# A change to a kernel

A Trainium2 kernel in raw Bass. Each change is traced through the code before it is run; then its result is given, and at the end why.

## The inputs

From the reference program:

~~~python
D_MODEL = 1024
BATCH = 1
SEQ = 2048
DEPTH = 1
DEC_BATCH = 8
DEC_SEQ = 4
PAST_LEN = 16384
PAGE_SIZE = 128
W_A = D_MODEL // 2
HGRN_EXPAND = 128
H_A = W_A // HGRN_EXPAND
DK = HGRN_EXPAND
DV = W_A // H_A
CHUNK = 32
W_B = D_MODEL // 2
POOL_WINDOWS = (2, 4, 8, 16)
N_POOL_GROUPS = len(POOL_WINDOWS)
G_B = W_B // N_POOL_GROUPS
POOL_BUF = max(POOL_WINDOWS) - 1
D_IN = 4 * W_A + 2 * W_B + 2 * D_MODEL
EPS = 1e-6
kernel_name = 'hgrn2_pool_gated_hybrid_step'
_drawn_inputs = setup_inputs
def setup_inputs(seed: int = 0) -> dict:
    key = jax.random.key(seed)
    ks = jax.random.split(key, 14)
    nrm = lambda k, s: jax.random.normal(k, s, jnp.float32)
    return {
        'x_prompt': nrm(ks[0], (BATCH, SEQ, D_MODEL)),
        'x_sample': nrm(ks[1], (DEC_BATCH, DEC_SEQ, D_MODEL)),
        'state_hgrn': 0.5 * nrm(ks[2], (DEPTH, DEC_BATCH, H_A, DK, DV)),
        'state_pool': nrm(ks[3], (DEPTH, DEC_BATCH, POOL_BUF, W_B)),
        'norm_g': 1.0 + 0.02 * nrm(ks[4], (DEPTH, D_MODEL)),
        'w_in': nrm(ks[5], (DEPTH, D_MODEL, D_IN)) * D_MODEL ** -0.5,
        'lb_logits': 0.1 * nrm(ks[6], (DEPTH + 1, W_A)),
        'hgrn_norm_g': 1.0 + 0.02 * nrm(ks[7], (DEPTH, DV)),
        'w_proj_a': nrm(ks[8], (DEPTH, W_A, D_MODEL)) * W_A ** -0.5,
        'w_pool': nrm(ks[9], (DEPTH, N_POOL_GROUPS, G_B, G_B)) * G_B ** -0.5,
        'pool_scale': 1.0 + 0.1 * nrm(ks[10], (DEPTH, W_B)),
        'w_proj_b': nrm(ks[11], (DEPTH, W_B, D_MODEL)) * W_B ** -0.5,
        'w_out': nrm(ks[12], (DEPTH, D_MODEL, D_MODEL)) * D_MODEL ** -0.5,
        'final_norm_g': 1.0 + 0.02 * nrm(ks[13], (D_MODEL,)),
    }
def setup_inputs(seed=0):
    import zlib
    import numpy as np
    out = dict(_drawn_inputs(seed))
    spreads = {}
    factors = {}
    for name, (base, spread) in spreads.items():
        noise = np.random.default_rng([zlib.crc32(name.encode()), seed]).standard_normal(out[name].shape)
        drawn = base * np.exp(spread * noise) if base else spread * noise
        out[name] = __import__('jax').numpy.asarray(drawn.astype(out[name].dtype))
    for name, factor in factors.items():
        out[name] = (out[name] * factor).astype(out[name].dtype)
    return out
~~~

## The kernel

This version passes the check below. Parts that the changes do not touch are left out, as marked.

~~~python
from contextlib import ExitStack
import numpy as np
import concourse.bass as bass
from concourse import mybir
F32 = mybir.dt.float32
F32R = mybir.dt.float32r
U32 = mybir.dt.uint32
ALU = mybir.AluOpType
ACT = mybir.ActivationFunctionType
P = 128
D = 1024
KD = D // P
SEQ = 2048
NB, NT = 8, 4
SAMPLE = NB * NT
T = 416
TILES = (SEQ + SAMPLE) // T
H = 4
G = 4
CHUNK = 32
NG = 3
PT = T - SAMPLE
BUF = 15
WINDOWS = (2, 4, 8, 16)
# ... lines 25 to 40 left out
SLOT = {u: s for s, u in enumerate(UNITS)}
# ... lines 42 to 45 left out
ACC = {a: n for n, a in enumerate(ACCS)}
# ... lines 47 to 61 left out
        if _s == 4 * _h + 9:
            B5_USES.append(("o", _h))
    if _s == XNORM:
        B4_USES.append(("xssq", 0))
B5_USES.append(("yssq", 0))
C_NG, C_GN, C_PS, C_FG, C_LB = 0, 8, 9, 13, 21
# ... lines 68 to 74 stand in the diff
KJ = 4
DQ, DG, DR0, DR1, DK, C_FAC = 0, 4, 5, 8, 10, 14
POOL_OUT = 3
RC_FIRST = G + 1
YNORM = 4
def step_kernel(nc, xT, w_all, consts, w_pool, s_in, buf_in, yT, sp_out, pp_out, ss_out, ps_out):
    with ExitStack() as ctx:
        start = (int(nc.sbuf_base) + 63) // 64 * 64
        top = [start]
        def put(name, shape, dt=F32, at=None, parts=P):
            size = 4 * int(np.prod(shape))
            if at is None:
                at = top[0]
                top[0] += (size + 31) // 32 * 32
            return nc.alloc_sbuf_tensor_at(name, [parts, *shape], dt, offset=at)
        def region(size):
            at = top[0]
            top[0] += (size + 31) // 32 * 32
            return at
        B = 4 * T
        BS = (B + 255) // 256 * 256
# ... lines 96 to 101 left out
        h_at = region(2 * KD * BS)
        hhi = [put(f"hhi{k}", [T], F32R, h_at + k * BS) for k in range(KD)]
        hlo = [put(f"hlo{k}", [T], F32R, h_at + (KD + k) * BS) for k in range(KD)]
        pads = [h_at + k * BS + B for k in range(2 * KD)]
        def pad(name, shape):
            assert 4 * int(np.prod(shape)) <= BS - B
            return put(name, shape, F32, pads.pop())
        y_at = region(2 * KD * BS)
# ... lines 110 to 112 left out
        r1 = region(16 * B)
        mhi = [put(f"mhi{k}", [T], F32R, r1 + k * B) for k in range(KD)]
        mlo = [put(f"mlo{k}", [T], F32R, r1 + (KD + k) * B) for k in range(KD)]
        r2 = region(KD * B)
        xin = put("xin", [KD, T], F32, r2)
        own = region(2 * B)
        hg = [r1 + i * B for i in range(16)] + [r2 + i * B for i in range(8)] + [own, own + B]
        names = ["b", "d", "dl", "e1", "e2", "e4", "e30", "e31", "q20", "q21", "ga0", "ga1", "ga2", "os",
                 "osq", "rst", "og0", "og1", "sf0", "sf1", "qf0", "qf1", "kin0", "kin1", "vt", "logf"]
        buf = {n: put("h_" + n, [T], F32, at) for n, at in zip(names, hg)}
# ... lines 123 to 127 left out
        q2 = [buf["q20"], buf["q21"]]
# ... lines 129 to 132 left out
        r3 = region(10 * B + 128)
        gA = [put(f"gA{i}", [T], F32, r3 + a * B) for i, a in enumerate((0, 2, 4))]
        gB = [put(f"gB{i}", [T], F32, r3 + a * B) for i, a in enumerate((1, 3, 5))]
        mA = [put(f"mA{i}", [T], F32, r3 + (6 + i) * B) for i in range(2)]
        mB = [put(f"mB{i}", [T], F32, r3 + (8 + i) * B) for i in range(2)]
        s_all = put("s_all", [4, P], F32, r3)
        h0 = [put(f"h0_{k}", [T], F32, r3 + k * B) for k in range(KD)]
        bg_own = region(B)
        bg = [put("bg0", [T], F32, bg_own), put("bg1", [T], F32, r3 + 4 * B), put("bg2", [T], F32, r3 + 5 * B)]
        pa = put("pa", [BUF + T], F32, r3 + 6 * B)
        pb = put("pb", [BUF + T], F32, r3 + 6 * B + 1728)
        pooled = [put(f"pooled{i}", [T], F32, r3 + 6 * B + 3456 + i * B) for i in range(2)]
        h32 = [put(f"h32_{i}", [T], F32, r3 + (4 + i) * B) for i in range(2)]
        ysq = [put(f"ysq{i}", [T], F32, r3 + i * B) for i in range(2)]
        yacc = put("yacc", [T], F32, r3 + 6 * B)
        yrs = put("yrs", [T], F32, r3 + 8 * B)
        xsq_at = region(2 * B)
        xsq = [put(f"xsq{i}", [T], F32, xsq_at + i * B) for i in range(2)]
        xacc_at = region(B)
        xacc = put("xacc", [T], F32, xacc_at)
        sqh_at = region(B)
        sqh = put("sqh", [T], F32R, sqh_at)
        sql = {n: put(f"sql_{n}", [T], F32R, at) for n, at in (("head", hg[names.index("osq")]), ("x", xacc_at),
                                                               ("y", r3 + 6 * B))}
        xrs = xsq[0]
        xr_at = region(KD * B)
# ... lines 159 to 168 stand in the diff
        qr0 = put("qr0", [NG, 3, CHUNK])
        qr1 = put("qr1", [NG, 2, CHUNK])
        kj4 = put("kj4", [NG, 4, CHUNK])
        q4 = [put(f"q4_{i}", [NG, 4, CHUNK]) for i in range(2)]
        wph, wplo = put("wph", [G, P], F32R, kj_at), put("wplo", [G, P], F32R, kj_at + 4 * G * P)
        assert kj_at + 8 * G * P <= top[0]
        pooled_hi = [put(f"pooled_hi{i}", [T], F32R, hg[names.index(n)]) for i, n in enumerate(("e1", "e2"))]
        pooled_lo = [put(f"pooled_lo{i}", [T], F32R, hg[names.index(n)]) for i, n in enumerate(("e4", "e30"))]
# ... lines 177 to 180 left out
        ats = pad("ats", [SAMPLE])
# ... lines 182 to 184 left out
        exts_size = 4 * G * NB * (BUF + NT)
        pas_size = 4 * NB * (BUF + NT)
        exts = put("exts", [G, NB, BUF + NT], F32, xsq_at)
        pas = put("pas", [NB, BUF + NT], F32, xsq_at + exts_size)
        pbs = put("pbs", [NB, BUF + NT], F32, xsq_at + exts_size + pas_size)
        assert exts_size + 2 * pas_size <= 3 * B
        wpl = put("wpl", [G, P])
        cst = pad("cst", [C_N])
        smask = put("smask", [T])
        smask_s = pad("smask_s", [SAMPLE])
# ... lines 195 to 200 stand in the diff
        lb = pad("lb", [8, H])
        eps_t = pad("eps_t", [1])
        rc = put("rc", [G, BUF])
        ptmp = pad("ptmp", [BUF])
        assert top[0] <= nc.sbuf_usable_end, (top[0], nc.sbuf_usable_end)
        lb0, oml, noml = lb[:, 0], lb[:, 1], lb[:, 2]
        Z = [ctx.enter_context(nc.psum_tensor(f"Z{i}", [P, 512], F32)) for i in range(NZ)]
        B4, B5, B6, B7 = [ctx.enter_context(nc.psum_tensor(f"B{i}", [P, 512], F32)) for i in range(4, 8)]
        def sem(name):
            return ctx.enter_context(nc.semaphore(name))
        w_landed = [sem(f"w_landed{i}") for i in range(RAW)]
        w0_landed = [sem(f"w0_landed{i}") for i in range(EARLY - RAW)]
        x0_landed = [sem(f"x0_landed{i}") for i in range(4)]
        xin_landed, xres_landed, cst_landed = sem("xin_landed"), sem("xres_landed"), sem("cst_landed")
        wpl_landed = sem("wpl_landed")
        s0_landed, buf_landed = [sem(f"s0_landed{i}") for i in range(2)], sem("buf_landed")
        y_stored, snew_stored, ends_stored = sem("y_stored"), sem("snew_stored"), sem("ends_stored")
        acc_done, tv_done, tk_done, sc_done = sem("acc_done"), sem("tv_done"), sem("tk_done"), sem("sc_done")
        p_done, o_done, ssq_done, mix_done = sem("p_done"), sem("o_done"), sem("ssq_done"), sem("mix_done")
        xssq_done, yssq_done = sem("xssq_done"), sem("yssq_done")
        whi_made, sq_made, sg_made, sb_made = sem("whi_made"), sem("sq_made"), sem("sg_made"), sem("sb_made")
        logf_made, exp_made, osq_made, rst_made = sem("logf_made"), sem("exp_made"), sem("osq_made"), sem("rst_made")
        xsq_made, xrs_made, hhi_made = sem("xsq_made"), sem("xrs_made"), sem("hhi_made")
        yhi_made, mhi_made, ysq_made, yrs_made = sem("yhi_made"), sem("mhi_made"), sem("ysq_made"), sem("yrs_made")
        lbe_made = sem("lbe_made")
        wlo_made, kin_made, b_made, d_made = sem("wlo_made"), sem("kin_made"), sem("b_made"), sem("d_made")
        q_made, s_made, s0_copied, og_made = sem("q_made"), sem("s_made"), sem("s0_copied"), sem("og_made")
        t1_made, ylo_made, rc_used, pooled_made = sem("t1_made"), sem("ylo_made"), sem("rc_used"), sem("pooled_made")
        hist_kept, ybm_made, mlo_made = sem("hist_kept"), sem("ybm_made"), sem("mlo_made")
        h32_made, hlo_made, y_made, vms_made = sem("h32_made"), sem("hlo_made"), sem("y_made"), sem("vms_made")
        lb_made, zeroed, ptmp_made = sem("lb_made"), sem("zeroed"), sem("ptmp_made")
        wph_made, wplo_made, pmh_made, pml_made = sem("wph_made"), sem("wplo_made"), sem("pmh_made"), sem("pml_made")
        x0_summed, gained, scaled = sem("x0_summed"), sem("gained"), sem("scaled")
        kj_made, dq_made, ktm_made, vtm_made = sem("kj_made"), sem("dq_made"), sem("ktm_made"), sem("vtm_made")
        ssplit, xsplit, ysplit = sem("ssplit"), sem("xsplit"), sem("ysplit")
# ... lines 236 to 241 stand in the diff
        def first(t):
            return isinstance(t, int) and t == 0
        def rows(g, j):
            r = 3 - j if g == 1 else j
            return slice(r * CHUNK, (r + 1) * CHUNK)
        def nth(t, per, i):
            return t * per + (i + 1)
# ... lines 249 to 269 left out
        def s_value(t, last, h, i):
            return t * 4 * H + h * (NG + NB if last else 4) + i + 1
        def p_value(t, last, h, i):
            return t * H + h * (3 if last else 1) + i + 1
        def win_value(t, last, g, level, sample=False):
# ... lines 275 to 280 left out
        def _(sp):
# ... lines 282 to 294 left out
            def tile(t, last):
                for s in range(NU):
# ... lines 297 to 305 left out
                    if s == 6 and last:
                        sp.wait_ge(ysplit, t)
                        sp.dma_start(s0[0][:], s_in[0]).then_inc(s0_landed[0], 16)
                        sp.wait_ge(h32_made, (TILES - 1) * KD)
                        sp.dma_start(exts[:, :, :, 0:BUF], buf_in).then_inc(buf_landed, 16)
                    if s == 14 and last:
                        sp.wait_ge(y_stored, 16 * (TILES - 1))
                        sp.dma_start(s0[1][:], s_in[1]).then_inc(s0_landed[1], 16)
                    if last and s in (15, 19, 23, 27):
                        h = (s - 15) // 4
                        sp.wait_ge(s_made, s_value(t, last, h, NG + NB - 1))
                        sp.dma_start(ss_out[h], snew[min(h, 1)][:]).then_inc(snew_stored, 16)
                        if h < 2:
                            sp.wait_ge(o_done, nth(t, H, h))
                            sp.dma_start(s0[h][:], s_in[h + 2]).then_inc(s0_landed[h], 16)
# ... lines 321 to 326 left out
                if last:
                    sp.dma_start(sp_out, carry[:]).then_inc(ends_stored, 16)
                    sp.wait_ge(ybm_made, nth(t, G, G - 1))
                    sp.dma_start(pp_out, ext[:, :, PT:PT + BUF]).then_inc(ends_stored, 16)
                    sp.dma_start(ps_out, exts[:, :, :, NT:NT + BUF]).then_inc(ends_stored, 16)
                    parts = [(POOL_OUT, POOL_OUT + 2), (0, 2), (POOL_OUT + 2, KD - 1), (KD - 1, KD), (2, POOL_OUT)]
                    for lo, hi in parts:
                        if hi <= POOL_OUT:
                            sp.wait_ge(y_made_pool, hi)
                        else:
                            sp.wait_ge(y_made, t * KD + hi - POOL_OUT)
                        sp.dma_start(yT[t, :, lo:hi, :], xres[:, lo:hi, :]).then_inc(y_stored, 16)
# ... lines 339 to 349 left out
        def _(pe):
# ... lines 351 to 355 left out
            def small(t, last, s):
                for h in range(H):
                    base = 4 * h
                    if s == base + 12:
# ... lines 360 to 362 left out
                    if s == base + 6:
# ... lines 364 to 366 left out
                        elif last:
                            pe.wait_ge(s_made, s_value(t, last, h - 1, NG + NB - 1))
                        else:
                            pe.wait_ge(s_made, s_value(t, last, h - 1, 3))
                        transposes(B6, vt, tv_done, vt)
                    if s == base + 7:
# ... lines 373 to 377 left out
                        else:
                            pe.wait_ge(ktm_made, nth(t, H, h - 1))
                        transposes(B7, kj4[:].rearrange("p g j n -> p (g j n)"), tk_done, e4)
# ... lines 381 to 383 left out
                        for g in range(NG):
                            after = [qr0[:, g].rearrange("p j n -> p (j n)"), qr1[:, g].rearrange("p j n -> p (j n)"),
                                     q2[h % 2][:, g * P + 3 * CHUNK:(g + 1) * P]]
                            for j in range(3):
                                at = g * P + j * CHUNK
                                pe.matmul(B4[rows(g, j), at + CHUNK:(g + 1) * P], e4[:, at:at + CHUNK],
                                          after[j], start=True, stop=True)
                            for j in (3, 0, 1, 2):
                                c = slice(g * P + j * CHUNK, g * P + (j + 1) * CHUNK)
# ... lines 393 to 401 stand in the diff
                            mm = pe.matmul(B6[:, 3 * P:4 * P], ktm[:, 3, :], vtm[:, 3, :], start=True, stop=True)
                        mm.then_inc(p_done, 1)
                        if last:
                            pe.wait_ge(vms_made, 2 * h + 1)
                            sample_products(B7, vms[0])
                    if s == base + 9:
                        outputs(t, last, h)
                    if s == base + 9 and last:
                        pe.wait_ge(s_made, s_value(t, last, h, NG - 1))
                        pe.wait_ge(vms_made, 2 * h + 2)
                        sample_products(B6, vms[1])
                if s in MIX_SLOT:
# ... lines 414 to 416 left out
                    if g == 1:
                        pe.wait_ge(ktm_made, nth(t, H, H - 1))
                    if g < 2:
                        pe.wait_ge(s_made, s_value(t, last, H - 1, NG + NB - 1 if last else 3))
                    else:
                        pe.wait_ge(ybm_made, nth(t, G, g - 2))
                    three((B6, B7)[g % 2][:, 0:T], (wph[:, g, :], wplo[:, g, :]),
# ... lines 424 to 426 left out
                    pe.wait_ge(xsplit, t + 1)
                    sum_squares(B4, "x").then_inc(xssq_done, 1)
                if s == YNORM and not first(t):
                    y_squares(t - 1, False)
            def transposes(bank, src, done, rest):
                for g in range(NG):
# ... lines 433 to 439 stand in the diff
                mm = sum_squares(B5, "y", not last)
                if last:
                    pe.wait_ge(ysq_made, nth(t, KD, KD - 1))
                    mm = pe.matmul(B5[:, 0:T], ones_r[:].bitcast(F32), ysq[(KD - 1) % 2][:], start=False, stop=True)
                mm.then_inc(yssq_done, 1)
            def sum_squares(bank, what, final=True):
                pe.matmul(bank[:, 0:T], ones_r[:], sqh[:], start=True, stop=False)
                return pe.matmul(bank[:, 0:T], ones_r[:], sql[what][:], start=False, stop=final)
            def outputs(t, last, h):
                pe.wait_ge(b4_read, b4_done(t, "scores", h))
                pe.wait_ge(b5_read, b5_done(t, "o", h) - 1)
                for g in range(3):
                    c = slice(g * P, (g + 1) * P)
                    pe.matmul(B5[:, c], vtm[:, g, :], at_sb[:, c], start=(g == 0), stop=False,
                              skip_group_check=True)
                a3 = ats[:] if last else at_sb[:, PT:T]
                pe.matmul(B5[:, PT:T], vtm[:, 3, :], a3, start=False, stop=False,
                          skip_group_check=True)
                pe.wait_ge(s_made, s_value(t, last, h, NG - 1))
                pe.wait_ge(s0_copied, nth(t, H, h))
                pe.wait_ge(q_made, nth(t, 3 * H, 3 * h + 2))
                for g in range(NG):
                    pe.matmul(B5[:, g * P:(g + 1) * P], s_all[:, g, :],
                              q4[h % 2][:, g].rearrange("p j n -> p (j n)"), start=False, stop=False,
                              skip_group_check=True)
                if not last:
# ... lines 466 to 476 stand in the diff
                out = Z[ACC[acc] % NZ][:, 0:T]
                for i, (k, hi, lo, ready, value) in enumerate(blocks):
                    if ready is not None:
                        pe.wait_ge(ready, value)
                    mm = part(s, out, k, hi, lo, i == 0, i == len(blocks) - 1)
                mm.then_inc(acc_done, 1)
# ... lines 483 to 485 left out
            def part(s, out, k, hi, lo, first, final):
                c = slice(k * P, (k + 1) * P)
                return three(out, (whi[s % RING][:, c], wlo[s % RING][:, c]), (hi[:], lo[:]), first, final)
            def tile(t, last):
                for s, (kind, i) in enumerate(UNITS):
                    if first(t) and s == 6:
                        pe.wait_ge(masks, MASKS)
# ... lines 493 to 538 left out
            def late_low(u):
# ... lines 540 to 548 left out
                for k in range(KD):
                    mm = pe.matmul(out, wlo[u][:, k * P:(k + 1) * P], hhi[k][:], start=False, stop=(k == KD - 1))
                mm.then_inc(acc_done, 1)
# ... lines 552 to 555 left out
            def x_squares():
                for i in range(2):
                    pe.wait_ge(x0_summed, KD - 3 + i)
                    mm = pe.matmul(B4[:, 0:T], ones_r[:].bitcast(F32), h0[i][:], start=(i == 0), stop=(i == 1))
                mm.then_inc(xssq_done, 1)
            pe.wait_ge(zeroed, ZEROED)
            for _ in range(WARM):
                pe.matmul(B5[:, 0:PT], ones_r[:].bitcast(F32), at_sb[:, 0:PT], start=True, stop=True)
# ... lines 564 to 568 left out
        def _(act):
            def split(t, n):
                raw_landed(act, t, n)
                act.activation(whi[n % RING][:], raw(t, n)[:], ACT.Copy).then_inc(whi_made, 1)
# ... lines 573 to 579 left out
            def x_norm(value, out):
                act.wait_ge(xssq_done, value)
                act.activation(out[:], B4[:, 0:T], ACT.Ln, bias=eps_t[:], scale=1.0 / D).then_inc(b4_read, 1)
            def x_norm_exp(value, b4_value, out):
                act.wait_ge(b4_read, b4_value)
                act.activation(out[:], out[:], ACT.Exp, scale=-0.5).then_inc(xrs_made, 1)
            def h_hi(value, k):
                act.wait_ge(h32_made, (value - 2) * KD + k + 1)
                act.activation(hhi[k][:], h32[k % 2][:], ACT.Copy).then_inc(hhi_made, 1)
# ... lines 589 to 610 left out
            def tile(t, last):
                for s in range(NU):
# ... lines 613 to 617 left out
                    for h in range(H):
# ... lines 619 to 622 left out
                        if s == 4 * h + 3 and not first(t):
                            act.wait_ge(acc_done, acc_ready(t, "i", h))
                            z = z_bank("i", h)
                            v, zv = [a[:, 0:PT].rearrange("p (g j n) -> p g j n", g=NG, n=CHUNK) for a in (vt, z)]
                            act.activation(v[:, 0:NG:2], zv[:, 0:NG:2], ACT.Copy)
                            act.activation(v[:, 1, ::-1], zv[:, 1], ACT.Copy)
                            act.activation(vt[:, PT:T], z[:, PT:T], ACT.Copy).then_inc(z_sem("i", h), 1)
                        if s == 4 * h + 4:
                            sigmoid(t, "g", h, ga[h % 3], sg_made)
                        if s == 4 * h + 6:
                            act.wait_ge(tv_done, nth(t, H, h))
# ... lines 634 to 639 stand in the diff
                            act.activation(o_sb[:], B5[:, 0:T], ACT.Copy).then_inc(b5_read, 1)
                        if s == 4 * h + 13:
                            act.wait_ge(og_made, nth(t, H, h))
                            act.activation(yhi[h][:], og[h % 2][:], ACT.Copy).then_inc(yhi_made, 1)
                    if s % 4 == 0 and 4 <= s <= 24:
                        act.preload_act_table_set(LN_EXP)
# ... lines 646 to 651 left out
                    for g in range(G):
                        if s == 17 + 2 * g and not first(t):
# ... lines 654 to 656 left out
                            if last:
                                act.activation(ext[:, g, BUF:BUF + PT], z[:, 0:PT], ACT.Copy)
                                act.activation(exts[:, g, :, BUF:BUF + NT],
                                               z[:, PT:T].rearrange("p (b n) -> p b n", n=NT),
                                               ACT.Copy).then_inc(z_sem("u", g), 1)
                            else:
                                act.activation(ext[:, g, BUF:EXT], z[:, 0:T], ACT.Copy).then_inc(z_sem("u", g), 1)
# ... lines 664 to 667 left out
                    if s == 20:
# ... lines 669 to 671 left out
                        act.activation(wph[:], wpl[:], ACT.Copy).then_inc(wph_made, 1)
                    if s in MEANS_SPLIT:
# ... lines 674 to 679 left out
                        act.activation(pooled_hi[g % 2][:], pooled[g % 2][:], ACT.Copy).then_inc(pmh_made, 1)
                    if s in MIX_SLOT:
                        g = MIX_SLOT[s]
                        act.wait_ge(ybm_made, nth(t, G, g))
                        act.activation(yhi[4 + g][:], bg[g % 3][:], ACT.Copy).then_inc(yhi_made, 1)
# ... lines 685 to 695 left out
                    if kind == "y":
                        act.wait_ge(merged, nth(t, KD, j))
                        act.activation(mhi[j][:], mA[j % 2][:], ACT.Copy).then_inc(mhi_made, 1)
# ... lines 699 to 706 left out
            def y_norm(t):
                act.wait_ge(yssq_done, t + 1)
                act.activation(yrs[:], B5[:, 0:T], ACT.Ln, bias=eps_t[:], scale=1.0 / D).then_inc(b5_read, 1)
# ... lines 710 to 752 left out
        def _(dve):
            def split(t, n):
                dve.wait_ge(whi_made, nth(t, NU, n))
                dve.tensor_tensor(wlo[n % RING][:], raw(t, n)[:], whi[n % RING][:].bitcast(F32),
                                  ALU.subtract).then_inc(wlo_made, 1)
            def h_block(value, k):
                if k == 0:
                    dve.wait_ge(xrs_made, value)
                if 2 <= k < KD:
                    dve.wait_ge(hlo_made, (value - 1) * KD + k - 1)
# ... lines 763 to 766 left out
                if k:
                    dve.wait_ge(hhi_made, (value - 1) * KD + k)
                    dve.tensor_tensor(hlo[k - 1][:], h32[(k - 1) % 2][:], hhi[k - 1][:].bitcast(F32),
                                      ALU.subtract).then_inc(hlo_made, 1)
            def gated(t, kind, i, out, made, scalar):
                dve.wait_ge(made, nth(t, 4, i))
                dve.scalar_tensor_tensor(out=out[:], in0=z_bank(kind, i)[:, 0:T], scalar=scalar, in1=out[:],
                                         op0=ALU.mult, op1=ALU.mult).then_inc(z_sem(kind, i), 1)
            def sums(t, last, h):
                dve.wait_ge(logf_made, nth(t, H, h))
                parts = [(0, PT, CHUNK, smask[:, 0:PT]), (PT, T, NT, smask_s[:])] if last else [(0, T, CHUNK, smask[:])]
                for lo, hi, n, mask in parts:
                    ins = dve.tensor_tensor_scan(bc[:, lo:hi], mask, logf[:, lo:hi], 0.0, ALU.mult, ALU.add)
                ins.then_inc(b_made, 1)
                dve.wait_ge(b_made, nth(t, H, h))
                for out, at, sign in ((dd, 0, 1), (dl, 1, -1)):
                    for lo, hi, n, _ in parts:
                        v = bc[:, lo:hi].rearrange("p (c n) -> p c n", n=n)
                        m = n // 2 if at == 0 else n - 1
                        r = v[:, :, m:m + 1].broadcast_to([P, (hi - lo) // n, n])
                        o = out[:, lo:hi].rearrange("p (c n) -> p c n", n=n)
                        a, b = (v, r) if sign == 1 else (r, v)
                        ins = dve.tensor_tensor(o, a, b, ALU.subtract)
                    ins.then_inc(d_made, 1)
            def queries(t, h):
                dve.wait_ge(z_sem("q", h), z_done(t, "q", h))
                dve.wait_ge(exp_made, nth(t, 4 * H, 4 * h))
                dve.tensor_tensor(q2[h % 2][:], qf[h % 2][:], e3[h % 2][:], ALU.mult).then_inc(q_made, 1)
# ... lines 795 to 797 left out
                for at, src in ((DQ + 1, d), (DR0 + 1, d[:, :, 1:3]), (DR1 + 1, d[:, :, 2:3]), (DK + 1, d[:, :, 3:0:-1])):
                    dve.tensor_copy(fac[:, :, at:at + src.shape[2]], src).then_inc(dq_made, 1)
# ... lines 800 to 805 left out
                dve.tensor_tensor(q4[h % 2][:], q2[h % 2][:, 0:PT].rearrange("p (g j n) -> p g j n", g=NG, n=CHUNK),
                                  dec[:, :, DQ:DQ + 4].unsqueeze(3).broadcast_to([P, NG, 4, CHUNK]),
                                  ALU.mult).then_inc(q_made, 1)
            def chunk_decay(h):
                return e3[h % 2][:, 0:PT].rearrange("p (g j n) -> p g j n", g=NG, n=CHUNK)[:, :, :, CHUNK - 1]
            def scores(t, last, h):
# ... lines 812 to 816 left out
                dve.copy_predicated(at_sb[:, 0:PT], cmask[:].bitcast(U32).rearrange("p a b -> p (a b)"),
                                    B4[:, 0:PT])
                out3, mask3 = (ats[0:SAMPLE, :], cmask_s[0:SAMPLE]) if last else (
                    at_sb[0:SAMPLE, PT:T], cmask[0:SAMPLE, 0:1, 0:SAMPLE])
                dve.copy_predicated(out3, mask3.bitcast(U32).rearrange("p a b -> p (a b)"),
                                    B4[0:SAMPLE, PT:T]).then_inc(b4_read, 1)
            def decayed_keys(t, h):
                dve.wait_ge(k_made, nth(t, 2 * H, 2 * h + 1))
                k2 = e4[:, 0:PT].rearrange("p (g j n) -> p g j n", g=NG, n=CHUNK)
                q = q2[h % 2][:, 0:PT].rearrange("p (g j n) -> p g j n", g=NG, n=CHUNK)
                def decayed(out, src, factors):
                    dve.tensor_tensor(out, src, factors.unsqueeze(len(src.shape) - 1).broadcast_to(list(src.shape)),
# ... lines 829 to 834 left out
            def update(t, last, h, g):
                if g == 0:
                    dve.wait_ge(p_done, p_value(t, last, h, 0))
                else:
                    dve.wait_ge(s_made, s_value(t, last, h, g - 1))
                s_in = s_all[:, g, :] if g else carry[:, h, :]
                s_out = carry[:, h, :] if g == (NG - 1 if last else NG) else s_all[:, g + 1, :]
# ... lines 842 to 847 stand in the diff
                if last:
                    for b in range(4):
                        sample_update(t, h, b)
            def sample_update(t, h, b):
                if b % 4 == 0:
                    dve.wait_ge(p_done, p_value(t, True, h, 1 + b // 4))
                if b == 0:
                    dve.wait_ge(s0_landed[h % 2], 16 * (h // 2 + 1))
                    if h:
                        dve.wait_ge(snew_stored, 16 * h)
                e = PT + b * NT + NT - 1
                dve.scalar_tensor_tensor(out=snew[min(h, 1)][:, b, :], in0=s0[h % 2][:, b, :], scalar=e3[h % 2][:, e:e + 1],
                                         in1=(B7, B6)[b // 4][:, (b % 4) * P:(b % 4 + 1) * P], op0=ALU.mult,
                                         op1=ALU.add).then_inc(s_made, 1)
            def means(t, last, g):
                w = WINDOWS[g]
                src, srcs = (pb, pbs) if g % 2 else (pa, pas)
                n = PT if last else T
# ... lines 866 to 870 left out
                dve.tensor_tensor(ptmp[:], src[:, BUF:2 * BUF], rc[:, g, :], ALU.mult).then_inc(ptmp_made, 1)
                dve.scalar_tensor_tensor(out=pooled[g % 2][:, BUF:n], in0=src[:, 2 * BUF:BUF + n], scalar=1.0 / w,
                                         in1=ext[:, g, 2 * BUF:BUF + n], op0=ALU.mult, op1=ALU.subtract)
                if last:
                    dve.scalar_tensor_tensor(
                        out=pooled[g % 2][:, PT:T].rearrange("p (b n) -> p b n", n=NT), in0=srcs[:, :, BUF:BUF + NT],
                        scalar=1.0 / w, in1=exts[:, g, :, BUF:BUF + NT], op0=ALU.mult, op1=ALU.subtract)
                dve.wait_ge(ptmp_made, nth(t, G, g))
                dve.tensor_tensor(pooled[g % 2][:, 0:BUF], ptmp[:], ext[:, g, BUF:2 * BUF],
                                  ALU.subtract).then_inc(pooled_made, 1)
# ... lines 881 to 889 left out
            def merged_rest(t, j):
                dve.wait_ge(mhi_made, nth(t, KD, j))
                dve.tensor_tensor(mlo[j][:], mA[j % 2][:], mhi[j][:].bitcast(F32), ALU.subtract).then_inc(mlo_made, 1)
# ... lines 893 to 898 left out
            def tile(t, last):
                for s in range(NU):
# ... lines 901 to 904 left out
                        scale(*UNITS[s - 1])
                    if (s + AHEAD < NU or not last) and not (first(t) and s + AHEAD < FIRST):
                        split(t, s + AHEAD)
                    if s == 0 and not first(t):
                        residual(t - 1, KD - 1)
                    if s == 9 and first(t):
# ... lines 911 to 917 stand in the diff
                        output(t - 1, range(2 * s - 10, 2 * s - 8))
                    if s % 4 == 2 and 10 <= s <= 22:
                        h = (s - 10) // 4
                        dve.wait_ge(osq_made, nth(t, H, h))
                        if h:
                            dve.wait_ge(ssq_done, nth(t, H, h - 1))
# ... lines 924 to 930 left out
                    for h in range(H):
# ... lines 932 to 942 left out
                            if h and last:
                                updates(t, last, h - 1)
                            queries(t, h)
                        if s == 4 * h + 5:
                            decayed_keys(t, h)
                        if s == 4 * h + 7:
# ... lines 949 to 962 stand in the diff
                        if s == 4 * h + 9 and last:
                            for b in range(4, NB):
                                sample_update(t, h, b)
                        if s == 4 * h + 13:
                            dve.wait_ge(yhi_made, nth(t, 8, Y_ORDER.index(h)))
                            dve.tensor_tensor(ylo[h][:], og[h % 2][:], yhi[h][:].bitcast(F32),
                                              ALU.subtract).then_inc(ylo_made, 1)
# ... lines 970 to 981 left out
                    if s == 21:
                        dve.wait_ge(wph_made, t + 1)
                        dve.tensor_tensor(wplo[:], wpl[:], wph[:].bitcast(F32), ALU.subtract).then_inc(wplo_made, 1)
                    if s in MEANS_SPLIT:
                        g = MEANS_SPLIT[s]
                        dve.wait_ge(pmh_made, nth(t, G, g))
                        dve.tensor_tensor(pooled_lo[g % 2][:], pooled[g % 2][:], pooled_hi[g % 2][:].bitcast(F32),
                                          ALU.subtract).then_inc(pml_made, 1)
                    if s in MIX_SLOT:
# ... lines 991 to 993 left out
                        dve.tensor_tensor(bg[g % 3][:], (B6, B7)[g % 2][:, 0:T], bg[g % 3][:],
                                          ALU.mult).then_inc(ybm_made, 1)
                        dve.wait_ge(yhi_made, nth(t, 8, Y_ORDER.index(4 + g)))
                        dve.tensor_tensor(ylo[4 + g][:], bg[g % 3][:], yhi[4 + g][:].bitcast(F32),
                                          ALU.subtract).then_inc(ylo_made, 1)
# ... lines 999 to 1010 left out
                    if s == 27 and not last:
                        for g in range(G):
                            ins = dve.memset(rc[:, g, :], 1.0 / WINDOWS[g])
                        ins.then_inc(rc_used, 1)
# ... lines 1015 to 1025 left out
            def split_squares(src, what, made, value):
                dve.tensor_copy(sqh[:], src[:]).then_inc(made[0], 1)
                dve.wait_ge(made[0], value)
                dve.tensor_tensor(sql[what][:], src[:], sqh[:].bitcast(F32), ALU.subtract).then_inc(made[1], 1)
# ... lines 1030 to 1035 left out
            zero = [ext[:, :, 0:BUF], carry[:], at_sb[:], ats[:], fac[:], ktm[:, 3, :], vtm[:, 3, :]]
# ... lines 1037 to 1045 left out
            dve.tensor_tensor(lb[:, 3], l0, lb[:, 5], ALU.subtract).then_inc(lb_made, 1)
            dve.tensor_tensor(lb[:, 4], l1, lb[:, 5], ALU.subtract).then_inc(lb_made, 1)
            def weighted_lo(k):
                dve.wait_ge(hhi_made, k + 1)
                dve.scalar_tensor_tensor(out=hlo[k][:], in0=xin[:, k, :], scalar=cst[:, C_NG + k:C_NG + k + 1],
                                         in1=hhi[k][:].bitcast(F32), op0=ALU.mult,
                                         op1=ALU.subtract).then_inc(hlo_made, 1)
            def scale(kind, i):
# ... lines 1054 to 1057 left out
                if kind == "i":
# ... lines 1059 to 1062 left out
                    dve.tensor_tensor(vt[:, PT:T], z[:, PT:T], xrs0[:, PT:T], ALU.mult).then_inc(z_sem(kind, i), 1)
# ... lines 1064 to 1101 left out
            dve.wait_ge(masks, MASKS)
            dve.wait_ge(xrs_made, 1)
# ... lines 1104 to 1109 left out
        def _(pool):
            count = [0]
            def step(ins):
                ins.then_inc(masks, 1)
                count[0] += 1
                pool.wait_ge(masks, count[0])
# ... lines 1116 to 1125 left out
            def wins(level):
                return lambda lo, hi: (pa, pb)[level % 2][:, lo:hi]
            def windows(t, last, g):
# ... lines 1129 to 1133 left out
                for level in range(g + 1):
                    w = 1 << level
                    n = PT if last else T
# ... lines 1137 to 1142 left out
                    else:
                        src = wins(level - 1)
                        a, b = src(first, BUF + n), src(first - w, BUF + n - w)
                    pool.tensor_tensor(wins(level)(first, BUF + n), a, b, ALU.add).then_inc(win_made, 1)
                    if last:
                        e = BUF + NT
# ... lines 1149 to 1182 left out
            for value, m in ((1.0, ones[:]), (0.0, ident[:]), (1.0, cmask[:]), (1.0, cmask_s[:]), (1.0, bmask[:]),
                             (1.0, smask[:]), (1.0, smask_s[:]), (0.0, fset[:])):
                step(pool.memset(m, value))
            step(pool.affine_select(out=ident[:], in_=ident[:], compare_op=ALU.not_equal, fill=1.0, base=0,
                                    pattern=[[-1, P]], channel_multiplier=1))
            for at in (DQ, DR0, DR1, DK):
                step(pool.memset(fset[:, :, at:at + 1], 1.0))
            step(pool.memset(smask[:].rearrange("p (c n) -> p c n", n=CHUNK)[:, :, 0:1], 0.0))
            step(pool.memset(smask_s[:].rearrange("p (c n) -> p c n", n=NT)[:, :, 0:1], 0.0))
            step(pool.affine_select(out=cmask[:], in_=cmask[:], compare_op=ALU.is_ge, fill=0.0, base=0,
                                    pattern=[[0, NG], [1, P]], channel_multiplier=-1))
            step(pool.memset(cmask[:, 1, :], 1.0))
            for j in range(4):
                m = cmask[rows(1, j), 1, :]
                step(pool.affine_select(out=m, in_=m, compare_op=ALU.is_ge, fill=0.0, base=-j * CHUNK,
                                        pattern=[[1, P]], channel_multiplier=-1))
            m = cmask_s[:]
            step(pool.affine_select(out=m, in_=m, compare_op=ALU.is_ge, fill=0.0, base=0,
# ... lines 1201 to 1213 stand in the diff
            tile(TILES - 1, True)
def column_block(w, c):
    k = w.shape[0] // P
    return w[:, c:c + P].reshape(k, P, P).transpose(1, 0, 2).reshape(P, k * P)
def kernel(x_prompt, x_sample, state_hgrn, state_pool, norm_g, w_in, lb_logits, hgrn_norm_g, w_proj_a, w_pool,
           pool_scale, w_proj_b, w_out, final_norm_g):
# ... lines 1220 to 1225 left out
    x = np.concatenate([xp.reshape(SEQ, D), xs.reshape(SAMPLE, D)]).reshape(TILES, T, KD, P).transpose(0, 3, 2, 1)
# ... lines 1227 to 1239 left out
    arrays = {
        "xT": x, "w_all": np.stack(blocks), "consts": consts, "w_pool": wp[0].transpose(1, 0, 2),
        "s_in": sh[0].transpose(1, 2, 0, 3), "buf_in": spl[0].reshape(NB, BUF, G, P).transpose(3, 2, 0, 1),
    }
    arrays = {n: np.ascontiguousarray(v) for n, v in arrays.items()}
    outs = {"yT": x.shape, "sp_out": (P, H, P), "pp_out": (P, G, BUF), "ss_out": (H, P, NB, P),
            "ps_out": (P, G, NB, BUF)}
# ... lines 1247 to 1252 left out
    y = np.asarray(r["yT"]).transpose(0, 3, 2, 1).reshape(SEQ + SAMPLE, D)
    return (
        np.ascontiguousarray(y[:SEQ]).reshape(1, SEQ, D),
        np.ascontiguousarray(y[SEQ:]).reshape(NB, NT, D),
        np.ascontiguousarray(np.asarray(r["sp_out"]).transpose(1, 0, 2)).reshape(1, 1, H, P, P),
        np.ascontiguousarray(np.asarray(r["pp_out"]).transpose(2, 1, 0)).reshape(1, 1, BUF, G * P),
        np.ascontiguousarray(np.asarray(r["ss_out"]).transpose(2, 0, 1, 3)).reshape(1, NB, H, P, P),
        np.ascontiguousarray(np.asarray(r["ps_out"]).transpose(2, 3, 1, 0)).reshape(1, NB, BUF, G * P),
    )
~~~

## The check

Each version is built for the chip and then run in the instruction-level simulator with its race detector on. The run must end, and the outputs must be finite and agree with the reference within bounds. A version can fail by a data race, a semaphore race, a deadlock, NaN or inf, wrong values, a read of memory that it has not written, or a refusal by the build. The simulator fills memory that was never written with NaN and refuses most reads of bytes that still belong to an earlier tile. The race detector takes semaphore waits and drains, with what follows from them, as order. Queue order serves between TensorE's matmuls and transposes, except in the row-tile case below; on another engine it does not order a compute instruction's write after an earlier compute instruction's read, whatever the distance. It also counts as data races, when nothing orders them, two engines on one PSUM bank and 32-partition quadrant, reads included; two matmuls from different row tiles of one tiling mode into one bank and quadrant; and two Pool instructions in which different Q7 cores both read or both write the same 16 partitions, the cores being counted from each operand's start partition. A wait on an engine's compute instruction covers its earlier compute instructions. Most reads of SBUF or PSUM bytes last written under another tensor's name are refused, padding included.

## Change 1, to the kernel above

~~~diff
--- before.py
+++ after.py
@@ -68,7 +68,8 @@
 C_N = 29
 Y_ORDER = [k for _, k in sorted([(4 * h + 13, h) for h in range(H)]
                                 + [(s + 0.5, 4 + g) for s, g in MIX_SLOT.items()])]
-MASKS = 26
+MASKS = 24
+SMASKS = 10
 ZEROED = 9
 LN_EXP = "natural_log_exp_and_others"
 LB_STEPS = 8
@@ -159,10 +160,15 @@
         xres = put("xres", [KD, T], F32, xr_at)
         s0 = [put(f"s0_{i}", [NB, P], F32, at) for i, at in enumerate((r3 + 4 * 4 * P, xr_at))]
         snew = [put(f"snew{i}", [NB, P], F32, at) for i, at in enumerate((r3 + 4 * B, xr_at + 4 * NB * P))]
-        ktm = put("ktm", [4, P])
+        ktm_at = region(4 * 4 * P)
+        ktm = put("ktm", [4, P], F32, ktm_at)
+        ks = put("ks", [P], F32R, ktm_at + 3 * 4 * P)
+        so_at = [r3 + 7 * B, xr_at + 2 * 4 * NB * P]
+        so = [put(f"so{i}", [2, P], F32, at) for i, at in enumerate(so_at)]
+        vs = [put(f"vs{i}", [P], F32R, at + 2 * 4 * P) for i, at in enumerate(so_at)]
         vtm = put("vtm", [4, P])
         vms_at = region(2 * 4 * 4 * P)
-        vms = [put(f"vms{i}", [4, P], F32, vms_at + 4 * 4 * P * i) for i in range(2)]
+        vms = [put(f"vms{i}", [4, P], F32R, vms_at + 4 * 4 * P * i) for i in range(2)]
         xrs0 = put("xrs0", [T], F32, vms_at)
         wraw0 = [put(f"wraw0_{i}", [D], F32, xr_at + 4 * D * i) for i in range(EARLY - RAW)]
         kj_at = top[0]
@@ -195,6 +201,7 @@
         cmask = put("cmask", [NG, P])
         cmask_s = pad("cmask_s", [NB, NT])
         bmask = pad("bmask", [NB])
+        sel = [pad(f"sel{r}", [NB, NT]) for r in range(2)]
         ones = put("ones", [P], F32, sqh_at)
         ones_r = put("ones_r", [P], F32R)
         ident = put("ident", [P])
@@ -236,6 +243,8 @@
         ssplit_hi, xsplit_hi, ysplit_hi = sem("ssplit_hi"), sem("xsplit_hi"), sem("ysplit_hi")
         k_made, win_made, merged = sem("k_made"), sem("win_made"), sem("merged")
         xacc_made, yacc_made, masks = sem("xacc_made"), sem("yacc_made"), sem("masks")
+        smasks, so_done, so_made, split_k, split_v = (sem("smasks"), sem("so_done"), sem("so_made"), sem("split_k"),
+                                                      sem("split_v"))
         y_made_pool = sem("y_made_pool")
         z_read = [sem(f"z_read{i}") for i in range(NZ)]
         b4_read, b5_read = sem("b4_read"), sem("b5_read")
@@ -393,9 +402,13 @@
                                 pe.matmul(B4[rows(g, j), c], e2[:, c], e1[:, c], start=True, stop=True)
                         pe.matmul(B4[0:SAMPLE, PT:T], e2[:, PT:T], e1[:, PT:T], start=True,
                                   stop=True).then_inc(sc_done, 1)
+                        if last:
+                            sample_states(t, h)
                     if s == base + 8:
                         pe.wait_ge(ktm_made, nth(t, H, h))
                         pe.wait_ge(vtm_made, nth(t, H, h))
+                        if last:
+                            pe.wait_ge(so_made, h + 1)
                         for g in range(NG):
                             mm = pe.matmul(B6[:, g * P:(g + 1) * P], ktm[:, g, :], vtm[:, g, :], start=True, stop=True)
                         if not last:
@@ -433,7 +446,15 @@
                     pe.transpose(bank[:, g * P:(g + 1) * P], src[:, g * P:(g + 1) * P], ident[:])
                 pe.transpose(bank[0:SAMPLE, 3 * P:4 * P], rest[:, PT:T], ident[:]).then_inc(done, 1)
             def sample_products(bank, v):
-                pe.matmul(bank[:], ktm[:, 3, :], v[:], start=True, stop=True).then_inc(p_done, 1)
+                pe.matmul(bank[:], ks[0:3 * SAMPLE], v[0:3 * SAMPLE], start=True, stop=True).then_inc(p_done, 1)
+            def sample_states(t, h):
+                pe.wait_ge(s0_landed[h % 2], 16 * (h // 2 + 1))
+                pe.wait_ge(vtm_made, nth(t, H, h))
+                for b in range(NB):
+                    r, j = divmod(b, 4)
+                    mm = pe.matmul(B6[j * CHUNK:(j + 1) * CHUNK, r * P:(r + 1) * P], q2[h % 2][:, PT:T],
+                                   s0[h % 2][:, b, :], start=True, stop=True)
+                mm.then_inc(so_done, 1)
             def y_squares(t, last):
                 pe.wait_ge(ysplit, t + 1)
                 pe.wait_ge(b5_read, b5_done(t, "yssq", 0) - 1)
@@ -466,11 +487,10 @@
                     mm = pe.matmul(B5[:, PT:T], s_all[:, 3, :], q2[h % 2][:, PT:T], start=False, stop=True,
                                    skip_group_check=True)
                 if last:
-                    pe.wait_ge(s0_landed[h % 2], 16 * (h // 2 + 1))
-                    for b in range(NB):
-                        c = PT + b * NT
-                        mm = pe.matmul(B5[:, c:c + NT], s0[h % 2][:, b, :], q2[h % 2][:, c:c + NT],
-                                       start=False, stop=(b == NB - 1), skip_group_check=True)
+                    pe.wait_ge(smasks, SMASKS)
+                    for r in range(2):
+                        mm = pe.matmul(B5[:, PT:T], so[h // 2][:, r, :], sel[r][:].rearrange("p b n -> p (b n)"),
+                                       start=False, stop=(r == 1), skip_group_check=True)
                 mm.then_inc(o_done, 1)
             def product(t, s, acc, blocks):
                 opened(t, acc)
@@ -634,6 +654,10 @@
                             act.activation(vtm[:, 0:3, :], B6[:, 0:3 * P].rearrange("p (g v) -> p g v", v=P), ACT.Copy)
                             act.activation(vtm[0:SAMPLE, 3, :], B6[0:SAMPLE, 3 * P:4 * P],
                                            ACT.Copy).then_inc(vtm_made, 1)
+                        if s == 4 * h + 7 and last:
+                            act.wait_ge(so_done, h + 1)
+                            act.activation(so[h // 2][:], B6[:, 0:2 * P].rearrange("p (r v) -> p r v", v=P),
+                                           ACT.Copy).then_inc(so_made, 1)
                         if s == 4 * h + 9:
                             act.wait_ge(o_done, nth(t, H, h))
                             act.activation(osq[:], B5[:, 0:T], ACT.Square).then_inc(osq_made, 1)
@@ -842,6 +866,13 @@
                 decay = dec[:, g, DG:DG + 1] if g < NG else e3[h % 2][:, T - 1:T]
                 dve.scalar_tensor_tensor(out=s_out, in0=s_in, scalar=decay, in1=B6[:, g * P:(g + 1) * P],
                                          op0=ALU.mult, op1=ALU.add).then_inc(s_made, 1)
+            def split_rows(out, src, made, value, places):
+                hi, lo = places
+                dve.tensor_copy(out[0:SAMPLE], src).then_inc(made, 1)
+                dve.tensor_copy(out[hi * SAMPLE:(hi + 1) * SAMPLE], src)
+                dve.wait_ge(made, value)
+                return dve.tensor_tensor(out[lo * SAMPLE:(lo + 1) * SAMPLE], src, out[0:SAMPLE].bitcast(F32),
+                                         ALU.subtract)
             def updates(t, last, h):
                 for g in range(NG if last else NG + 1):
                     update(t, last, h, g)
@@ -911,7 +942,7 @@
                         counts()
                     if s == 50 and first(t):
                         for v in vms:
-                            dve.memset(v[:], 0.0)
+                            dve.memset(v[:].bitcast(F32), 0.0)
                     if s == YNORM - 2 and not first(t):
                         y_split(t - 1, False)
                     if 5 <= s <= 8 and not first(t):
@@ -949,14 +980,23 @@
                             scores(t, last, h)
                             dve.wait_ge(tk_done, nth(t, H, h))
                             dve.tensor_copy(ktm[:, 0:3, :], B7[:, 0:3 * P].rearrange("p (g v) -> p g v", v=P))
-                            dve.tensor_copy(ktm[0:SAMPLE, 3, :], B7[0:SAMPLE, 3 * P:4 * P]).then_inc(ktm_made, 1)
+                            rest = B7[0:SAMPLE, 3 * P:4 * P]
+                            if last:
+                                split_rows(ks, rest, split_k, 2 * h + 1, (1, 2)).then_inc(ktm_made, 1)
+                            else:
+                                dve.tensor_copy(ktm[0:SAMPLE, 3, :], rest).then_inc(ktm_made, 1)
                         if s == 4 * h + 6:
                             if last:
                                 dve.wait_ge(vtm_made, nth(t, H, h))
+                                v = vs[h // 2]
+                                split_rows(v, vtm[0:SAMPLE, 3, :], split_v, 2 * h + 1, (2, 1)).then_inc(split_v, 1)
+                                dve.wait_ge(split_v, 2 * h + 2)
+                                dve.wait_ge(smasks, SMASKS)
+                                n = 3 * SAMPLE
                                 for half in range(2):
                                     dve.tensor_tensor(
-                                        vms[half][0:SAMPLE], vtm[0:SAMPLE, 3:4, :].broadcast_to([SAMPLE, 4, P]),
-                                        bmask[0:SAMPLE, 4 * half:4 * half + 4].unsqueeze(2).broadcast_to([SAMPLE, 4, P]),
+                                        vms[half][0:n], v[0:n].bitcast(F32).unsqueeze(1).broadcast_to([n, 4, P]),
+                                        bmask[0:n, 4 * half:4 * half + 4].unsqueeze(2).broadcast_to([n, 4, P]),
                                         ALU.mult).then_inc(vms_made, 1)
                         if s == 4 * h + 8 and h == H - 1:
                             updates(t, last, h)
@@ -1201,13 +1241,26 @@
                                     pattern=[[NT, NB], [1, NT]], channel_multiplier=-1))
             step(pool.affine_select(out=m, in_=m, compare_op=ALU.is_ge, fill=0.0, base=0,
                                     pattern=[[-NT, NB], [0, NT]], channel_multiplier=1))
-            step(pool.affine_select(out=bmask[:], in_=bmask[:], compare_op=ALU.is_ge, fill=0.0, base=0,
-                                    pattern=[[-NT, NB]], channel_multiplier=1))
-            step(pool.affine_select(out=bmask[:], in_=bmask[:], compare_op=ALU.is_ge, fill=0.0, base=NT - 1,
-                                    pattern=[[NT, NB]], channel_multiplier=-1))
             step(pool.iota(rc[:], pattern=[[0, G], [1, BUF]], base=1, channel_multiplier=0,
                            allow_small_or_imprecise_dtypes=True))
             assert count[0] == MASKS
+            count[0] = 0
+            def sample_step(ins):
+                ins.then_inc(smasks, 1)
+                count[0] += 1
+                pool.wait_ge(smasks, count[0])
+            pool.wait_ge(xrs_made, 1)
+            for j in range(3):
+                m = bmask[j * SAMPLE:(j + 1) * SAMPLE]
+                sample_step(pool.affine_select(out=m, in_=m, compare_op=ALU.is_ge, fill=0.0, base=0,
+                                               pattern=[[-NT, NB]], channel_multiplier=1))
+                sample_step(pool.affine_select(out=m, in_=m, compare_op=ALU.is_ge, fill=0.0, base=NT - 1,
+                                               pattern=[[NT, NB]], channel_multiplier=-1))
+            for r in range(2):
+                sample_step(pool.memset(sel[r][:], 0.0))
+                sample_step(pool.affine_select(out=sel[r][:], in_=sel[r][:], compare_op=ALU.not_equal, fill=1.0,
+                                               base=r * P, pattern=[[-9 * NT, NB], [-1, NT]], channel_multiplier=1))
+            assert count[0] == SMASKS
             tile(0, False)
             with pool.Fori(1, TILES - 1) as t:
                 tile(t, False)
~~~

### Trace

1. Hunks in the diff's order.
- `MASKS` goes from 26 to 24, and `SMASKS = 10` is new.
- SBUF: `ks` (F32R) is laid over `ktm[:,3,:]`. `so` and `vs` go at `r3 + 7 * B` and `xr_at + 8192`. `vms` becomes F32R.
- `sel[0]` and `sel[1]` are two new pads.
- New semaphores: `smasks`, `so_done`, `so_made`, `split_k`, `split_v`.
- PE: calls `sample_states` at slot base+7 of the last tile, and waits on `so_made` at base+8.
- PE: `sample_products` contracts 96 rows of `ks` and `vms`. `sample_states` writes eight products into B6.
- PE `outputs`: eight `s0` matmuls become two with `so` and `sel`.
- ACT: copies B6[:, 0:256] to `so` at 4h+7.
- DVE: new helper `split_rows`. The `vms` memset is bitcast.
- DVE: at 4h+7 and 4h+6 it calls `split_rows` for `ks` and `vs`, and `vms` is made on 96 rows.
- Pool: the `bmask` steps move to `smasks`, and the `sel` steps are added.

2. Mask counts. `masks` steps: 8 memsets, 1 ident select, 4 `fset` memsets, 2 `smask` memsets, 1 `cmask` select, 1 memset, 4 row selects, 2 `cmask_s` selects, 1 iota: 24, equal to `MASKS`. `smasks` steps: 3×2 + 2×2 = 10, equal to `SMASKS`. Both asserts hold. Each Pool step waits for its own count, so the Q7 cores are ordered.

3. Contents of `sel`. The fill of 1.0 falls where r·128 + p − 36b − n = 0. For r=0, b=1, n=2 that is p=38 = 32·1 + 4 + 2: block j=1, query row 6, which is sample 1's token 2. For r=1, b=7, n=3: p = 252 + 3 − 128 = 127 = 96 + 31. `divmod(7, 4)` gives r=1, j=3, and row 31 is sample 7's last token. The selection is right. Size is 128 bytes, and a pad holds 1792 − 1664 = 128, so the `pad` assert holds. The remaining number of pads depends on lines left out.

4. Does `so[0]` overlap live data? With B=1664, r3+7B = 11648; `so0` spans 11648..12672 and `vs0` reaches 13184. `snew0` ends at 6656+4096 = 10752, and `s0_0` ends at 6144. `pa` spans 9984..11708 and `pb` 11712..13436, so both overlap. `windows` writes those after `u` units, which ACT copies from slot 17 on, after its `o_done` wait at slot 13 for head 1, the last reader of `so0`. The exact Pool wait is in lines left out, but the printed order leaves no visible overlap. `so1` and `vs1` end at xr_at+9728, below xres's 13312.

5. `sample_states`: is B6 free? At base+6 PE waits for head h−1's last `s_made` before `transposes(B6, ...)`. At base+7 it waits `vtm_made`, so ACT's reads of B6 are over. The eight matmuls have K=128 and output rows at 0, 32, 64 and 96: one row tile, column tiles at legal starts, each with start and stop. All 128 rows of columns 0..255 are written before `act.wait_ge(so_done, h + 1)`. PE waits `so_made` h+1 before it writes B6 again. No collision is visible, and every byte of `so` has a writer under its own name.

6. `ks` under its own name. In the last tile `if not last` guards the only printed matmul with `ktm[:, 3, :]`. `sample_products` reads `ks[0:96]`: rows 0..31 hi, 32..63 hi, 64..95 lo. `vs` with places (2, 1) is hi, lo, hi. The sum is hi·hi + hi·lo + lo·hi, as intended. `rest` is PSUM on quadrant 0 and the subtraction's other input is SBUF on quadrant 0. Only one PSUM tensor is read, which the Trainium skill's PSUM page allows. VectorE outputs at 32 and 64 are quadrant-aligned.

7. Same-engine read after write in `split_rows`. The lo subtraction reads `out[0:SAMPLE]`, written two instructions earlier on DVE. The Trainium skill's VectorE page says the queue's drain does not make that safe, so the helper waits: `dve.wait_ge(made, value)`. The counting of `made` therefore has to be run by hand.

8. `split_v` for `vs`. The first copy increments `split_v`, and the caller adds `.then_inc(split_v, 1)` on the returned subtraction: two per head. Head 0: wait 1 with count 1, then wait 2 with count 2. Head 1: wait 3 (2·1+1) with count 3, then wait 4. Head 3: waits 7 and 8. These match.

9. `split_k` for `ks`: does the same 2h+1 fit? The call is `split_rows(ks, rest, split_k, 2 * h + 1, (1, 2)).then_inc(ktm_made, 1)`. Inside, only `dve.tensor_copy(out[0:SAMPLE], src).then_inc(made, 1)` increments `split_k`; the second copy increments nothing. The returned subtraction increments `ktm_made`, not `split_k`. So `split_k` gains one per head.
- Head 0: the count becomes 1, wait 1, passes.
- Head 1: the count becomes 2, wait is 2·1+1 = 3, never met.
- Heads 2 and 3 would want 5 and 7 with counts of 3 and 4.
`split_k` is created by this diff, so unchanged left-out lines cannot increment it; the printed hunks hold every use. The call runs only under `if last`, in one tile, so no earlier tile adds to the count.

10. What that stall does. At head 1 of the last tile DVE's stream stops at the wait for 3. Its next `split_k` increment stands behind it, in head 2. `ktm_made` for head 1 is not posted, so PE stops at base+8, slot 12, on `pe.wait_ge(ktm_made, nth(t, H, h))`. `p_done` and `o_done` for head 1 never come, and SP stops on `s_made`. Nothing outside can release DVE.

11. Other places that could be met earlier. `vms` rows 0..95 are all rewritten before the 96-row read. The rewrite for head 1 waits `vtm_made`, whose transposes come after head 0's last product on PE. Rewriting `ks` for head 1 waits `tk_done`, also after that product in PE's order. `s0_landed` is now needed two slots earlier (slot 11 for head 1, loaded at SP's slot 14). Whether SP can run that far ahead rests on lines left out, and a failure there would also be a stall.

12. The build: `vms` products stream 512 F32R columns into one bank, `so` and `sel` are both F32, and the memset is bitcast to F32. No printed operand is illegal. No race shows in head 0 of the last tile. The certain fault, on every schedule, is the wait for `split_k` ≥ 3 with a count of 2, so the forecast is that the run stops for ever at head 1 of the last tile.

Verdict before the run: it deadlocks (chance of passing: 2 in 100).

### Result

The version deadlocked.

~~~text
DeadlockException: Deadlock detected!
simulate(): machine quiescent with 25 timeline(s) still parked — deadlock:
  core 0 I-10666: parked on SemWait { wait: SyncWait { sync_type: semaphore, id: 133, ant_name: Some("exp_made"), wait_mode: sem_ge_imm, wait_value: Some(75), wait_reg: None }, receive_overhead_ns: 35 }
  core 0 I-5009: parked on SemWait { wait: SyncWait { sync_type: semaphore, id: 175, ant_name: Some("ktm_made"), wait_mode: sem_ge_imm, wait_value: Some(18), wait_reg: None }, receive_overhead_ns: 12 }
  core 0 I-656: parked on SemWait { wait: SyncWait { sync_type: semaphore, id: 144, ant_name: Some("wlo_made"), wait_mode: sem_ge_imm, wait_value: Some(240), wait_reg: None }, receive_overhead_ns: 0 }
  core 0 I-7726: parked on SemWait { wait: SyncWait { sync_type: semaphore, id: 146, ant_name: Some("b_made"), wait_mode: sem_ge_imm, wait_value: Some(19), wait_reg: None }, receive_overhead_ns: 8 }
[cut]
~~~

## Trying a fix

Step 9 found this fault. The printed `ktm_made` wait for 18 is `nth(4, 4, 1)`, the PE stop of step 10. A repair can match the target to `split_k`'s one increment per head, so `h + 1`; `split_v` really gains two, so its targets stay.

~~~diff
--- before.py
+++ after.py
@@ -983,5 +983,5 @@
                             rest = B7[0:SAMPLE, 3 * P:4 * P]
                             if last:
-                                split_rows(ks, rest, split_k, 2 * h + 1, (1, 2)).then_inc(ktm_made, 1)
+                                split_rows(ks, rest, split_k, h + 1, (1, 2)).then_inc(ktm_made, 1)
                             else:
                                 dve.tensor_copy(ktm[0:SAMPLE, 3, :], rest).then_inc(ktm_made, 1)
~~~

The targets become 1, 2, 3 and 4, each met by the head's own first copy, so the subtraction stays ordered. PE reached `ktm_made` 18 after head 1's `s0_landed` wait, which lessens the load-order worry of step 11. Heads 2 and 3 now first use `so[1]` and `vs[1]` over `xres`; the likely risk is an overlap or a late load in left-out lines. Printed waits order every reuse that they show, so a pass is expected. Chance of passing: 87 in 100.

The patched version passed the check.

The run confirms that the `split_k` targets were the stall and that the version passes once they are `h + 1`; the patched version was not run on a chip. The patch cures the fault: the subtraction still waits for the first copy of its own head. It gives up no overlap and no part of the change, and no other printed place needs the same mending. The risk that the forecast placed in left-out lines did not show in the check.

## Why change 1 failed

A wait for at least a count can be met only if, on every trip, the increments of that semaphore that do not themselves stand behind the wait add up to at least the value. That rule comes from the code's counting. Before the change there was no `split_k`: one VectorE copy filled `ktm[0:SAMPLE, 3, :]`, and nothing on that engine read it back. The Trainium skill's page on debugging hangs lists unsatisfiable semaphore waits as a cause of kernel hangs, so a chip would hang too (not run).

The trace in hindsight. The forecast was right, and step 9 decided it. Step 10's PE stop is borne out by the printed message.

Step 10's "SP stops on `s_made`" is doubtful: a timeline is parked on `wlo_made` 240, likely SP, but the message names no engines.

Steps 4, 5 and 11 rested partly on left-out lines: the Pool wait before `pa` and `pb` are rewritten, B6's state for head 0, and SP's progress to the `s0` load. Step 3 left the number of free pads open. The patched version differs from the failing one only in the `split_k` value, so its pass settles these doubts for the check: none causes a failure there, the earlier `s0_landed` wait included.

To carry over. When one helper takes a semaphore and a wait value, and its callers chain different increments on the returned instruction, count the increments per trip separately for each call and compare their running total with that call's wait value on every trip; here the first trip agrees and the second does not.
